# A change to a kernel

A Trainium2 kernel in raw Bass. Each change is traced through the code before it is run; then its result is given, and at the end why.

## The inputs

From the reference program:

~~~python
D_MODEL = 1024
BATCH = 1
SEQ = 512
DEPTH = 2
EPS = 1e-6
ROPE_THETA = 10000.0
NEG = -1e30
TINY = 1e-30
Q_BLOCK = 128
NSA_HEADS = 8
NSA_KV_GROUPS = 2
NSA_HEAD_DIM = 64
CMP_BLOCK = 32
CMP_STRIDE = 16
CMP_HIDDEN = 4 * NSA_HEAD_DIM
SLC_BLOCK = 64
SLC_TOPK = 16
N_LOCAL_FORCED = 2
FORCE_BONUS = 1e4
SLC_Q_BLOCK = 64
WINDOW = 512
MLA_HEADS = 8
MLA_Q_LORA = 256
MLA_KV_LORA = 128
MLA_NOPE = 64
MLA_ROPE = 32
MLA_V = 64
D_FF = 4 * D_MODEL
NSA_Q_COLS = NSA_HEADS * NSA_HEAD_DIM
NSA_KV_COLS = 2 * NSA_KV_GROUPS * NSA_HEAD_DIM
NSA_GATE_COLS = 3 * NSA_HEADS
IN_SPLITS = (NSA_Q_COLS, NSA_KV_COLS, NSA_KV_COLS, NSA_KV_COLS, NSA_GATE_COLS,
             MLA_Q_LORA, MLA_KV_LORA, MLA_ROPE, D_MODEL, D_MODEL)
IN_COLS = sum(IN_SPLITS)
kernel_name = 'hybrid_nsa_mla_gated_block'
_gather_bg = jax.vmap(jax.vmap(lambda t, i: t[i]))
_drawn_inputs = setup_inputs
def setup_inputs(seed: int = 0) -> dict:
    key = jax.random.key(seed)
    ks = jax.random.split(key, 20)
    L = DEPTH
    hd = NSA_HEAD_DIM
    def nrm(k, shape, scale):
        return jax.random.normal(k, shape, jnp.float32) * scale
    def gain(k, shape):
        return 1.0 + nrm(k, shape, 0.02)
    return {
        'x': nrm(ks[0], (BATCH, SEQ, D_MODEL), 1.0),
        'attn_norm': gain(ks[1], (L, D_MODEL)),
        'w_in': nrm(ks[2], (L, D_MODEL, IN_COLS), D_MODEL ** -0.5),
        'cmp_pe': nrm(ks[3], (L, 2, CMP_BLOCK, hd), 0.1),
        'cmp_w1': nrm(ks[4], (L, 2, CMP_BLOCK * hd, CMP_HIDDEN), (CMP_BLOCK * hd) ** -0.5),
        'cmp_w2': nrm(ks[5], (L, 2, CMP_HIDDEN, hd), CMP_HIDDEN ** -0.5),
        'nsa_w_o': nrm(ks[6], (L, NSA_Q_COLS, D_MODEL), NSA_Q_COLS ** -0.5),
        'mla_q_norm': gain(ks[7], (L, MLA_Q_LORA)),
        'mla_kv_norm': gain(ks[8], (L, MLA_KV_LORA)),
        'mla_w_uq': nrm(ks[9], (L, MLA_Q_LORA, MLA_HEADS * (MLA_NOPE + MLA_ROPE)), MLA_Q_LORA ** -0.5),
        'mla_w_ukv': nrm(ks[10], (L, MLA_KV_LORA, MLA_HEADS * (MLA_NOPE + MLA_V)), MLA_KV_LORA ** -0.5),
        'mla_w_o': nrm(ks[11], (L, MLA_HEADS * MLA_V, D_MODEL), (MLA_HEADS * MLA_V) ** -0.5),
        'w_out': nrm(ks[12], (L, D_MODEL, D_MODEL), D_MODEL ** -0.5),
        'mlp_norm': gain(ks[13], (L, D_MODEL)),
        'w_up': nrm(ks[14], (L, D_MODEL, D_FF), D_MODEL ** -0.5),
        'w_down': nrm(ks[15], (L, D_FF, D_MODEL), D_FF ** -0.5),
        'final_norm': gain(ks[16], (D_MODEL,)),
    }
def setup_inputs(seed=0):
    import zlib
    import numpy as np
    out = dict(_drawn_inputs(seed))
    spreads = {}
    factors = {'attn_norm': 8.0,
     'cmp_pe': 2.711,
     'mla_q_norm': 8.0,
     'mla_kv_norm': 8.0,
     'final_norm': 2.846}
    for name, (base, spread) in spreads.items():
        noise = np.random.default_rng([zlib.crc32(name.encode()), seed]).standard_normal(out[name].shape)
        drawn = base * np.exp(spread * noise) if base else spread * noise
        out[name] = jnp.asarray(drawn.astype(out[name].dtype))
    for name, factor in factors.items():
        out[name] = (out[name] * factor).astype(out[name].dtype)
    return out
~~~

## The kernel

This version passes the check below. Parts that the changes do not touch are left out, as marked.

~~~python
from contextlib import ExitStack
import concourse.bass as bass
from concourse import mybir
F32 = mybir.dt.float32
R32 = mybir.dt.float32r
BF16 = mybir.dt.bfloat16
ACT = mybir.ActivationFunctionType
ALU = mybir.AluOpType
AX = mybir.AxisListType
P = 128
L = 2
S = 512
D = 1024
KT = D // P
QT = S // P
HD = 64
HEADS = 8
PAIRS = HEADS // 2
N_CMP = (S - 32) // 16 + 1
NC = 32
EPS = 1e-6
TINY = 1e-30
NSA_SCALE = HD ** -0.5
MLA_SCALE = 96 ** -0.5
NGATE = 2 * KT
PREFIX = [("KC", 0), ("VC", 0), ("KS", 0), ("V", 0), ("KW", 0), ("V", 1), ("Q", 0), ("CQ", 0), ("Q", 1), ("CQ", 1),
          ("W1", 0), ("CQ", 2), ("W1", 1), ("Q", 2), ("W1", 2), ("MISC", 0), ("W1", 3), ("Q", 3), ("W1", 4), ("GATE", 0),
          ("W1", 5), ("GATE", 1), ("W2K", 0), ("GATE", 2), ("W1", 6), ("GATE", 3), ("W1", 7), ("GATE", 4), ("W2V", 0)]
FIRST_GATE, EARLY = 5, 12
DURING = [("GATE", i) for i in range(FIRST_GATE, EARLY)] + [("MLA", 0)] + [("GATE", i) for i in range(EARLY, NGATE)]
LATE = [("MLA", 1), ("MLA", 2), ("WA", 0), ("MLA", 3), ("WA", 1), ("WA", 2), ("WA", 3)]
UNITS = PREFIX + DURING + LATE
UNIT = {item: u for u, item in enumerate(UNITS)}
U_WB = len(UNITS)
U_OUT = U_WB + KT // 2
U_MLP = U_OUT + KT
QUARTERS = 4
U_QUARTER = 2 * KT
NU = U_MLP + QUARTERS * U_QUARTER
SMALL_UNITS = ("W1", "W2K", "W2V")
SMALL = [u for u, item in enumerate(UNITS) if item[0] in SMALL_UNITS]
BIG = [u for u in range(NU) if u not in SMALL]
SN = {u: n for n, u in enumerate(SMALL)}
BN = {u: b for b, u in enumerate(BIG)}
NS, NB = len(SMALL), len(BIG)
BN.update({NU + b: NB + b for b in range(2)})
SMALL_AT = {("Q", 1): [0], ("CQ", 1): [1], ("CQ", 2): [2], ("Q", 2): [3], ("MISC", 0): [4], ("Q", 3): [5], ("GATE", 0): [6],
            ("GATE", 1): [7], ("GATE", 2): [8], ("GATE", 3): [9]}
def earlier(u):
    if u in SN:
        return SMALL[SN[u] - 2] if SN[u] >= 2 else -1
    return BIG[BN[u] - 2] if BN[u] >= 2 else BN[u] - 2
WUSED0 = 2
NSA_JOBS = [(t, e, br, qt) for t in range(PAIRS) for e in range(2) for br in range(2) for qt in reversed(range(QT))]
MLA_JOBS = [(t, e, 0, qt) for t in range(PAIRS) for e in range(2) for qt in reversed(range(QT))]
JOBS = NSA_JOBS + MLA_JOBS
NJ, NSA_NJ = len(JOBS), len(NSA_JOBS)
NHP = NJ // QT
NHEAD = 2 * HEADS
PT_STEP = 384
PT_LEN = 3 * PT_STEP + S
LAG_SUM, LAG_T, LAG_SPLIT, LAG_PV, LAG_O = 2, 3, 4, 6, 7
STEPS = NJ + LAG_O + 2
# ... lines 64 to 73 stand in the diff
                    (("WA", 3), (96, 97, 98, 99))):
    for piece, i in enumerate(steps):
        FILL[i].append((item, piece))
FIRST_STEP = {item: min(i for i in FILL if (item, 0) in FILL[i]) for item in DURING + LATE}
LAST_STEP = {item: max(i for i in FILL if any(item == x for x, _ in FILL[i])) for item in DURING + LATE}
SPLIT_STEP = {}
for u in range(UNIT[DURING[0]] + 1, U_WB + 1):
    SPLIT_STEP[u] = max(FIRST_STEP[UNITS[u - 1]],
                        max([LAST_STEP.get(UNITS[v], -1) + 1 for v in BIG if v < u and (u - v) % 2 == 0], default=0))
def tile_of(item, piece):
    name, i = item
    if name == "MLA":
        return [("MQ", i, 0), ("MQ", i, 1), ("MK", i, 0), ("MV", i, 0)][piece]
    if name == "WA":
        return ("A", 2 * i + piece // 2)
    return item
def ends(item, piece):
    return not (item[0] == "GATE" and piece < PIECES - 1 or item[0] == "WA" and piece % 2 == 0)
FIRST_TILES = [("KC", 0), ("VC", 0), ("KS", 0), ("KW", 0), ("Q", 0), ("CQ", 0), ("Q", 1), ("CQ", 1), ("CQ", 2), ("Q", 2),
               ("CM", 0), ("MISC", 0), ("CB", 0), ("CB", 1), ("GT", 0), ("Q", 3), ("HT", 0), ("GATE", 0), ("GATE", 1),
               ("W2K", 0), ("GATE", 2), ("CS", 0), ("GATE", 3), ("CS", 1), ("GATE", 4), ("HT", 1), ("W2V", 0)]
ENDED = [(i, tile_of(*piece)) for i in range(STEPS) for piece in FILL[i] if ends(*piece)]
TILES = FIRST_TILES + [t for _, t in ENDED]
TILE = {t: g for g, t in enumerate(TILES)}
G_OUT = len(TILES)
G_MLP = G_OUT + KT
NG = G_MLP + QUARTERS * U_QUARTER
GFREE0 = KT + 4
EMPTY = {}
for i, t in ENDED:
    EMPTY[t] = max([i + 1] + list(EMPTY.values()))
EMPTY_AT = {i: [t for t in EMPTY if EMPTY[t] == i] for i in range(-2, STEPS + 1)}
BANK = {t: g % 4 for g, t in enumerate(FIRST_TILES)}
for t in (("HT", 1), ("W2V", 0), ("WT", 0), ("WT", 1)):
    BANK[t] = 5
shared = [t for _, t in ENDED if t[0] != "WT"]
for n, t in enumerate(shared):
    BANK[t] = (n + 1 + BANK["GATE", FIRST_GATE - 1]) % 2
LAST_BANKS = [0, 1, 4, 5]
BANKS = [BANK[t] for t in TILES] + [LAST_BANKS[n % 4] for n in range(NG - G_OUT)]
BEFORE = [max([h for h in range(g) if BANKS[h] == BANKS[g]],
              default=max([-len(LAST_BANKS)] + [h - NG for h in range(NG) if BANKS[h] == BANKS[g]])) for g in range(NG)]
LAST_T = [max(g for g, t in enumerate(FIRST_TILES) if BANK[t] == 2 + i) for i in range(2)]
ROPED = [("KC", 0), ("KS", 0), ("KW", 0), ("Q", 0), ("Q", 1), ("Q", 2), ("Q", 3)]
PR_ATTN, PR_MLP, PR_QN, PR_KVN, PR_PE, NPAR = 0, 8, 16, 18, 19, 51
QK_AFTER = [NSA_NJ // 2, NSA_NJ, NSA_NJ + 8, NSA_NJ + 16]
V_AFTER = [8, NSA_NJ // QT, NSA_NJ // QT + 2, NSA_NJ // QT + 4]
MHI, MLO = {}, {}
for i in range(STEPS):
    for t in EMPTY_AT[i] + EMPTY_AT[i - 1]:
        if (t[0] in ("MK", "MV")) == (t in EMPTY_AT[i]) and t[0] in ("MQ", "MK", "MV"):
            MHI[t] = len(MHI)
    for name, p in DURING + LATE:
        if name == "MLA" and p < 2:
            if FIRST_STEP[name, p] == i:
                MHI["PE", p] = len(MHI)
            if FIRST_STEP[name, p] == i - 1:
                MLO["PE", p] = len(MLO)
    for t in EMPTY_AT[i - 2]:
        if t[0] == "MQ":
            MLO[t] = len(MLO)
NMHI, NMLO = len(MHI), len(MLO)
AREA = 10240
class Chain:
    def __init__(self, eng, sem):
        self.eng, self.sem, self.n = eng, sem, 0
    def restart(self):
        self.eng.sem_clear(self.sem)
        self.n = 0
    def mark(self, ins):
        ins.then_inc(self.sem, 1)
        self.n += 1
    def wait(self):
        self.eng.wait_ge(self.sem, self.n)
def build(nc, units, units_n, params, x_in, tables, cf32, cmasks, gates_dram, out):
    ctx = ExitStack()
    with ctx:
        def sb(name, shape, dt):
            return ctx.enter_context(nc.sbuf_tensor(name, shape, dt))
        def bank(name):
# ... lines 154 to 443 left out
        def _(act):
# ... lines 445 to 468 left out
            with act.Fori(0, L) as l:
# ... lines 470 to 563 left out
                def compressed_exp(i):
                    act.wait_ge(s_kpe, l + 1)
                    act.wait_ge(s_cmax, l * 2 + (i + 1))
                    act.activation(F[:, 6 + i, :], F[:, 4 + i, :], ACT.Exp).then_inc(s_cexp, 1)
                def compressed_hi(gr):
                    act.wait_ge(s_cT, l * 2 + (gr + 1))
                    act.activation(pcT[:, gr, 0, :], g_tile(("WT", gr))[:, :], ACT.Copy).then_inc(s_cThi, 1)
# ... lines 571 to 586 left out
                    if n == 6:
                        act.wait_ge(s_wused, l * NU + (UNIT["GATE", NGATE - 1] + 1 + WUSED0))
                    act.activation(F[half_, 4 + 2 * (n % 2), :], O[n % 2][64:128, :], ACT.Copy)
                    act.activation(o_place(n, 0), O[n % 2][0:64, :], ACT.Copy).then_inc(s_ohi, 1)
                def gate_tanh(i):
                    emptied(("GATE", i))
                    act.activation(Y[:, i % 2, :], Y[:, i % 2, :], ACT.Tanh, scale=0.5).then_inc(s_ty, 1)
                def mla_begin(p):
                    act.wait_ge(s_scores, l * NJ + QK_AFTER[p])
                    if p < 2:
                        for e in range(2):
                            ins = act.activation(MK[64:128, p, e, 0, :], kpe[64:128, :], ACT.Copy)
                        ins.then_inc(s_mhi, 1)
                def mla_q(p, e):
                    emptied(("MQ", p, e))
                    act.activation(MQ[:, p % 2, e, 0, :], E[:, e, :], ACT.Copy).then_inc(s_mhi, 1)
                def mla_k(p):
                    act.wait_ge(s_mready, l * 12 + (3 * p + 3))
                    for e in range(2):
                        ins = act.activation(MK[0:64, p % 2, e, 0, :], g_tile(("MK", p, 0))[64 * e:64 * e + 64, :], ACT.Copy)
                    ins.then_inc(s_mhi, 1)
                def mla_v(p):
                    act.wait_ge(s_pv, l * NHP + V_AFTER[p])
                    act.wait_ge(s_wused, l * NU + (UNIT["MLA", p] + 1 + WUSED0))
                    src = g_tile(("MV", p, 0))[:, :].rearrange("p (a n) -> p a n", n=HD)
                    act.activation(MV[p % 2][:, :, :, 0:HD].rearrange("p t e n -> p (t e) n"), src, ACT.Copy)\
                        .then_inc(s_mhi, 1)
                act.wait_ge(s_par, l + 1)
                act.wait_ge(s_init, 4)
                root(l * 2)
                for u, item in enumerate(PREFIX):
                    name, i = item
                    if u in BN and item != ("GATE", FIRST_GATE - 1):
                        split_hi(l, BIG[BN[u] + 2])
                    if u == 0:
                        spread(l * 2)
                    if name == "VC":
                        copies(0)
                    if name == "KS":
                        blocks_hi(0)
                    if item == ("V", 0):
                        k_hi(0)
                        copies(1)
                    if name == "KW":
                        blocks_hi(1)
                    if item == ("V", 1):
                        v_hi()
                        k_hi(1)
                    if item == ("CQ", 0):
                        q_hi(0)
                    if item == ("CQ", 1):
                        q_hi(1)
                    if name == "CQ":
                        c_square(i)
                    if item == ("Q", 2):
                        c_root()
                    if name == "MISC":
                        q_hi(2)
                        swap_key()
                    if item == ("Q", 3):
                        nsa_gates()
                        hidden_copy(0)
                        hidden_tanh(0)
                    if item in ROPED:
                        swap(ROPED.index(item))
                    if item == ("GATE", 0):
                        q_hi(3)
                        hidden_hi(0)
                    if item == ("GATE", 2):
                        kc_hi()
                    if item == ("W1", 7):
                        hidden_copy(1)
                        hidden_tanh(1)
                    if name == "GATE":
                        gate_tanh(i)
                    for n in SMALL_AT.get(item, []):
                        split_hi(l, SMALL[n])
                act.wait_ge(s_cspread, l * 2 + 2)
                for i in range(STEPS):
                    if 0 <= i - LAG_SPLIT < NJ:
# ... lines 667 to 677 stand in the diff
                            compressed_hi(t[1])
                        if t[0] == "MK":
                            mla_k(t[1])
                        if t[0] == "MV":
                            mla_v(t[1])
                    for t in EMPTY_AT[i - 1]:
                        if t[0] == "GATE":
                            gate_tanh(t[1])
                        if t[0] == "MQ":
                            mla_q(t[1], t[2])
                    j = i - LAG_O
                    if 0 <= j < NJ and closes(j) is not None:
                        output_hi(j, closes(j))
                    for u in SPLIT_STEP:
                        if SPLIT_STEP[u] == i:
                            split_hi(l, u)
                    for p in range(PAIRS):
                        if FIRST_STEP["MLA", p] == i:
                            mla_begin(p)
                    if 10 <= i < 13:
                        c_hi(i - 10)
                for m in range(KT):
                    if m % 2 == 0:
                        split_hi(l, U_WB + m // 2 + 1)
                    act.wait_ge(s_mg, l * KT + (m + 1))
                    act.activation(H[:, 0, m, :], F[:, 6 + m % 2, :], ACT.Copy, scale=0.5).then_inc(s_mghi, 1)
                for m in range(KT):
                    split_hi(l, U_OUT + m + 1)
                    square(l * 2 + 1, m, l * NG + (G_OUT + m + 1 + GFREE0), par[:, PR_MLP + m:PR_MLP + m + 1])
                def up(f):
                    for m in range(KT):
                        split_hi(l, U_MLP + m + 1, f)
                        if isinstance(f, int) and m == 0:
                            root(l * 2 + 1)
                            spread(l * 2 + 1)
                        act.wait_ge(s_gfree, l * NG + f * U_QUARTER + (G_MLP + m + 1 + GFREE0))
                        act.activation(H[:, 0, m, :], Y[:, m % 2, :], ACT.Square).then_inc(s_hhi, 1)
                up(0)
                with act.Fori(0, QUARTERS - 1) as f:
                    for m in range(KT):
                        split_hi(l, U_MLP + KT + m + 1, f)
                    up(f + 1)
                for m in range(KT):
                    split_hi(l, NU - KT + m + 1)
                    square(l * 2 + 2, m, (l + 1) * NG + (GFREE0 - KT + m + 1), nextgain[:, m:m + 1])
                split_hi(l, NU + 1)
            root(L * 2)
            spread(L * 2)
        @block.vector
        def _(dve):
            chain = Chain(dve, s_dvec)
            def split_lo(l, u, f=0):
                split_rounded(dve, l, u, f)
                dve.tensor_tensor(wslot(u)[:, 1, :], staged(u), wslot(u)[:, 0, :], ALU.subtract)\
                    .then_inc(s_wlon[SN[u] % 2] if u in SN else s_wlo[BN[u] % 2], 1)
            def rest(out_ap, full, scale, hi):
                return dve.scalar_tensor_tensor(out_ap, full, scale, hi, ALU.mult, ALU.subtract)
            def norm_sum(n, m, gain):
                dve.wait_ge(s_sq, n * KT + (m + 1))
                if m == 0:
                    dve.tensor_copy(F[:, 2, :], F[:, 0, :]).then_inc(s_sqadd, 1)
                else:
                    dve.wait_ge(s_sqadd, n * KT + m)
                    dve.tensor_tensor(F[:, 2, :], F[:, 2, :], F[:, m % 2, :], ALU.add).then_inc(s_sqadd, 1)
                dve.wait_ge(s_xhi, n * KT + (m + 1))
                rest(xg[:, 1, m, :], x[:, m, :], gain, xg[:, 0, m, :]).then_inc(s_xlo, 1)
            def norm_diagonals(n):
                dve.wait_ge(s_rms, n + 1)
                dve.reciprocal(rc[:, 0, :], rc[:, 1, :]).then_inc(s_rec, 1)
                dve.wait_ge(s_const, 48)
                dve.wait_ge(s_rec, n + 1)
                dve.tensor_tensor(F[:, 3, :].rearrange("p (q n) -> p q n", q=QT), ident.unsqueeze(1).broadcast_to([P, QT, P]),
                                  rc[:, 0, :].unsqueeze(2).broadcast_to([P, QT, P]), ALU.mult).then_inc(s_diag, 1)
            dve.sem_inc(s_gfree, GFREE0)
            dve.memset(eps, EPS).then_inc(s_init, 1)
            dve.wait_ge(s_params, 16)
            split_lo(0, 0)
            for m in range(KT):
                if m == 4:
                    split_lo(0, 1)
# ... lines 758 to 760 left out
            with dve.Fori(0, L) as l:
# ... lines 762 to 886 left out
                def compressed_weights(i):
                    dve.wait_ge(s_cexp, l * 2 + (i + 1))
                    e4 = F[:, 6 + i, :].rearrange("p (q h n) -> p q h n", q=2, h=HEADS)
                    e3 = F[:, 6 + i, :].rearrange("p (a n) -> p a n", n=NC)
                    m4 = mask01[:, 2 * i:2 * i + 2, :].unsqueeze(2).broadcast_to([P, 2, HEADS, NC])
                    tot = small[:, 2 + i, 0:16]
                    chain.mark(dve.tensor_tensor(e4, e4, m4, ALU.mult))
                    chain.wait()
                    chain.mark(dve.tensor_reduce(tot, e3, AX.X, ALU.add))
                    chain.wait()
                    chain.mark(dve.tensor_scalar(tot, tot, TINY, None, ALU.max))
                    chain.wait()
                    chain.mark(dve.reciprocal(tot, tot))
                    chain.wait()
                    own(("GT", 0))
                    chain.mark(dve.tensor_tensor(tot.rearrange("p (q h) -> p q h", q=2),
                                                 tot.rearrange("p (q h) -> p q h", q=2),
                                                 gt[:, 2 * i:2 * i + 2, 0:HEADS], ALU.mult))
                    chain.wait()
                    dve.tensor_tensor(e3, e3, tot.unsqueeze(2).broadcast_to([P, 16, NC]), ALU.mult).then_inc(s_cw, 1)
                def compressed_lo(gr):
                    dve.wait_ge(s_cThi, l * 2 + (gr + 1))
                    dve.tensor_tensor(pcT[:, gr, 1, :], g_tile(("WT", gr))[:, :], pcT[:, gr, 0, :], ALU.subtract)\
# ... lines 910 to 958 left out
                    both = MV[p % 2][:, :, :, :].rearrange("p t e n -> p (t e) n")
                    dve.tensor_tensor(both[:, :, HD:P], src, both[:, :, 0:HD], ALU.subtract).then_inc(s_gfree, 1)
                chain.restart()
                dve.wait_ge(s_xlo, l * 16 + 8)
                dve.tensor_copy(nextgain[:, :], par_all[:, bass.ds(l * NPAR + NPAR, KT)])
                dve.tensor_copy(par[:, 0:PR_QN], par_all[:, bass.ds(l * NPAR, PR_QN)])
                dve.tensor_scalar(par[:, PR_QN:PR_KVN], par_all[:, bass.ds(l * NPAR + PR_QN, 2)], MLA_SCALE, None, ALU.mult)
                dve.tensor_copy(par[:, PR_KVN:NPAR], par_all[:, bass.ds(l * NPAR + PR_KVN, NPAR - PR_KVN)]).then_inc(s_par, 1)
                dve.wait_ge(s_par, l + 1)
                norm_diagonals(l * 2)
                for u, item in enumerate(PREFIX):
                    name, i = item
                    if u == 0:
                        split_lo(l, BIG[2])
                        dve.wait_ge(s_rs, l * 2 + 1)
                        dve.tensor_tensor(cosR, cosN, rs[:, :], ALU.mult)
                        dve.tensor_tensor(sinR, sinN, rs[:, :], ALU.mult).then_inc(s_tab, 1)
                    if item in ROPED:
                        cosines(ROPED.index(item))
                    if name == "VC":
                        evac(item, item, E[:, 0, :])
                    if name == "CQ":
                        if i == 0:
                            dve.wait_ge(s_cc, l * 2 + 2)
                        if i == 1:
                            dve.wait_ge(s_tb, l * 2 + 2)
                        evac(item, item, E[:, i, :])
                    if name == "MISC":
                        evac(item, item, E[:, 5, :])
                        key_products()
                    if item == ("GATE", 0):
                        hidden_lo(0)
                    if item == ("GATE", 2):
                        kc_lo()
                    if name == "GATE":
                        if i >= 2:
                            dve.wait_ge(s_gst[i % 2], l * (16 * KT) + 16 * (i // 2))
                        evac(item, item, Y[:, i % 2, :])
                    if 0 < u and u in BN and item != ("GATE", FIRST_GATE - 1):
                        split_lo(l, BIG[BN[u] + 2])
                    if name == "VC":
                        blocks(0)
                    if name == "KS":
                        blocks_lo(0)
                    if item == ("V", 0):
                        blocks(1)
                    if name == "KW":
                        blocks_lo(1)
                    if item == ("V", 1):
                        v_lo()
                    if item == ("CQ", 0):
                        q_lo(0)
                    if item == ("CQ", 1):
                        q_lo(1)
                    if item == ("W1", 2):
                        c_diagonals()
                    if name == "MISC":
                        q_lo(2)
                        key_sum()
                        for c in range(3):
                            c_norm(c)
                    if item == ("Q", 3):
                        nsa_gates()
                        hidden_sum(0)
                        hidden(0)
                    if item in ROPED:
                        rotated(ROPED.index(item))
                    if item == ("GATE", 0):
                        q_lo(3)
                    if item == ("W1", 7):
                        hidden_sum(1)
                        hidden(1)
                    if item in (("GATE", 3), ("GATE", 4)):
                        compressed_max(i - 3)
                    for n in SMALL_AT.get(item, []):
                        split_lo(l, SMALL[n])
                for i in range(STEPS):
                    if i < NJ:
                        max_of(i)
                    if i % 2 == 0 and 0 <= i - LAG_SUM < NJ:
# ... lines 1039 to 1047 stand in the diff
                        if name == "WT":
                            compressed_lo(t[1])
                        if name == "GATE":
                            dve.wait_ge(s_gst[t[1] % 2], l * (16 * KT) + 16 * (t[1] // 2))
                            evac(t, t, Y[:, t[1] % 2, :])
                        if name == "MQ":
                            mla_rotate(t[1], t[2])
                        if name == "MK":
                            mla_k(t[1])
                        if name == "MV":
                            mla_v(t[1])
                        if name == "A":
                            gated_half(t[1])
# ... lines 1061 to 1068 stand in the diff
                    dve.wait_ge(s_mghi, l * KT + (m + 1))
                    rest(H[:, 1, m, :], F[:, 6 + m % 2, :], 0.5, H[:, 0, m, :]).then_inc(s_mglo, 1)
                for m in range(KT):
                    if m % 2 == 0:
                        split_lo(l, U_WB + m // 2 + 1)
                        dve.wait_ge(s_first, l * 8 + (4 + m // 2 + 1))
                    else:
                        dve.wait_ge(s_wused, l * NU + (U_WB + m // 2 + 1 + WUSED0))
                    dve.wait_ge(s_gld[m % 4], l * 32 + 16 * (m // 4 + 1))
                    dve.scalar_tensor_tensor(F[:, 4 + m % 2, :], F[:, m % 4, :], 1.0, b_tile(m)[:, :], ALU.add, ALU.mult)\
                        .then_inc(s_mab, 1)
                    if m > 0:
                        merged_lo(m - 1)
                    dve.wait_ge(s_mab, l * KT + (m + 1))
                    own(("A", m))
                    dve.tensor_tensor(F[:, 6 + m % 2, :], F[:, 4 + m % 2, :], half_out[m], ALU.add).then_inc(s_mg, 1)
                merged_lo(KT - 1)
                for m in range(KT):
                    split_lo(l, U_OUT + m + 1)
                    dve.wait_ge(s_wused, l * NU + (U_OUT + m + 1 + WUSED0))
                    dve.tensor_tensor(x[:, m, :], x[:, m, :], last_tile(m)[:, :], ALU.add).then_inc(s_gfree, 1)
                    norm_sum(l * 2 + 1, m, par[:, PR_MLP + m:PR_MLP + m + 1])
                def up(f):
                    for m in range(KT):
                        split_lo(l, U_MLP + m + 1, f)
                        if isinstance(f, int) and m == 0:
                            norm_diagonals(l * 2 + 1)
                            dve.wait_ge(s_rs, l * 2 + 2)
                        dve.wait_ge(s_wused, l * NU + f * U_QUARTER + (U_MLP + m + 1 + WUSED0))
                        dve.scalar_tensor_tensor(Y[:, m % 2, :], last_tile(m)[:, :], 0.0, rs[:, :], ALU.max, ALU.mult)\
                            .then_inc(s_gfree, 1)
                        dve.wait_ge(s_hhi, l * (QUARTERS * KT) + f * KT + (m + 1))
                        dve.wait_ge(s_hsq, l * (QUARTERS * KT) + f * KT + (m + 1))
                        dve.tensor_tensor(H[:, 1, m, :], F[:, m % 2, :], H[:, 0, m, :], ALU.subtract).then_inc(s_hlo, 1)
                def down(f, k):
                    split_lo(l, U_MLP + KT + k + 1, f)
                    dve.wait_ge(s_wused, l * NU + f * U_QUARTER + (U_MLP + KT + k + 1 + WUSED0))
                    dve.tensor_tensor(x[:, k, :], x[:, k, :], last_tile(k)[:, :], ALU.add).then_inc(s_gfree, 1)
                up(0)
                with dve.Fori(0, QUARTERS - 1) as f:
                    for k in range(KT):
                        down(f, k)
                    up(f + 1)
                for k in range(KT):
                    down(QUARTERS - 1, k)
                    norm_sum(l * 2 + 2, k, nextgain[:, k:k + 1])
                split_lo(l, NU + 1)
            norm_diagonals(L * 2)
            dve.wait_ge(s_rs, L * 2 + 1)
            for m in range(KT):
                dve.scalar_tensor_tensor(final[m], x[:, m, :], par_all[:, L * NPAR + m:L * NPAR + m + 1], rs[:, :],
                                         ALU.mult, ALU.mult).then_inc(s_fin, 1)
        @block.tensor
        def _(pe):
            def three(dst, a, b, first, last):
                pe.matmul(dst, a(0), b(0), start=first, stop=False)
                pe.matmul(dst, a(0), b(1), start=False, stop=False)
                return pe.matmul(dst, a(1), b(0), start=False, stop=last)
            def wtile(u, k, width=P):
                return lambda c: wslot(u)[:, c, k * width:(k + 1) * width]
            def rows(t, k):
                return lambda c: t[:, c, k, :]
            def tile(dst, u, t, first=None):
                for k in range(KT):
                    if first is not None:
                        first(k)
                    ins = three(dst, wtile(u, k), rows(t, k), k == 0, k == KT - 1)
                ins.then_inc(s_wused, 1)
            def mean_square(n):
                pe.wait_ge(s_sqadd, n * KT + KT)
                for tt in range(QT):
                    ins = pe.matmul(SB[1][:, tt:tt + 1], F[:, 2, tt * P:(tt + 1) * P], ones[:, 0:1], start=True, stop=True)
                ins.then_inc(s_ms, 1)
            def spread(n):
                pe.wait_ge(s_diag, n + 1)
                pe.matmul(SB[0][:, :], ones[:, :], F[:, 3, :], start=True, stop=True).then_inc(s_spread, 1)
            pe.sem_inc(s_wused, WUSED0)
            with pe.Fori(0, L) as l:
                def unit(u):
                    split_done(pe, l, u)
# ... lines 1149 to 1232 left out
                def weights_T(gr):
                    free(("WT", gr))
                    pe.wait_ge(s_cw, l * 2 + 2)
                    for qt in range(QT):
                        cols = (qt % 2) * 256 + gr * P
                        ins = pe.transpose(g_tile(("WT", gr))[:, qt * P:(qt + 1) * P], F[:, 6 + qt // 2, cols:cols + P],
# ... lines 1239 to 1255 left out
                def gate(i, piece):
# ... lines 1257 to 1262 left out
                    if piece == PIECES - 1:
# ... lines 1264 to 1318 left out
                    dst = SB[i % 2]
                    if i >= 2:
                        pe.wait_ge(s_exp, l * NJ + (i - 1))
                    if i < NSA_NJ:
                        for c in range(2):
                            pe.matmul(dst[:, 0:w], QS[:, 2 * t + e, qt * P:w], KN[:, br, t // 2, c, 0:w],
                                      start=(c == 0), stop=False)
                    else:
                        if qt == QT - 1:
                            pe.wait_ge(s_mlo, l * NMLO + (MLO["MQ", t, e] + 1))
                            emptied(("MK", t, 0))
                        three(dst[:, 0:w], lambda c: MQ[:, t % 2, e, c, qt * P:w], lambda c: MK[:, t % 2, e, c, 0:w],
                              True, False)
                    pe.matmul(dst[:, qt * P:w], identb, causal, start=False, stop=True).then_inc(s_scores, 1)
                def turn(j):
                    pe.wait_ge(s_scl, l * NJ + (j + 1))
                    if j >= 2:
                        pe.wait_ge(s_plo, l * NJ + (j - 1))
                    else:
                        pe.wait_ge(s_gfree, l * NG + (LAST_T[j] + 1 + GFREE0))
                    for kt in range(JOBS[j][3] + 1):
                        ins = pe.transpose(TP[j % 2][:, kt * P:(kt + 1) * P], F[:, j % FR, kt * P:(kt + 1) * P], ident)
                    ins.then_inc(s_trans, 1)
                def values(j):
                    t, e, br, kt = JOBS[j]
                    nsa, slot = j < NSA_NJ, (j // QT) % 2
                    n = (0 if nsa else HEADS) + 2 * t + e
                    dst = O[n % 2]
                    opens = kt == QT - 1 and br == 0
                    pe.wait_ge(s_plo, l * NJ + (j + 1))
                    if opens and n == 1:
                        emptied(("WT", 1))
                    if opens and n >= 2:
                        pe.wait_ge(s_ofree, l * NHEAD + (n - 1))
                    if opens and not nsa and e == 0:
                        emptied(("MV", t, 0))
                    if nsa and br == 1 and kt == 0:
                        gr, b = t // 2, 2 * (t % 2) + e
                        emptied(("WT", gr))
                        for c in range(2):
                            pe.matmul(dst[:, :], vblk[:, gr, b, :], pcT[:, gr, c, :], start=False, stop=False,
                                      skip_group_check=True)
                    v = VN[:, kt, br, t // 2, :] if nsa else MV[t % 2][:, kt, e, :]
                    for c in range(2):
                        ins = pe.matmul(dst[:, kt * P:S], v, PT[:, slot, c, kt * S:(kt + 1) * S - kt * P],
                                        start=opens and c == 0, stop=closes(j) is not None and c == 1,
                                        skip_group_check=True)
                    if kt == 0:
                        ins.then_inc(s_pv, 1)
                def nsa_half(i, piece):
                    u, m = UNIT["WA", i], 2 * i + piece // 2
                    if piece == 0:
                        unit(u)
                        pe.wait_ge(s_olo, l * NHEAD + HEADS)
                    if piece % 2 == 0:
                        free(("A", m))
                    for k in (2 * (piece % 2), 2 * (piece % 2) + 1):
                        ins = three(g_tile(("A", m))[:, :], wtile(u, 4 * (m % 2) + k), rows(on if k < 3 else xg, k),
                                    k == 0, k == 3)
                    if piece % 2 == 1:
                        ins.then_inc(s_first if m % 2 == 0 else s_wused, 1)
                def between(item, piece):
                    name, i = item
                    if name == "GATE":
                        gate(i, piece)
                    elif name == "MLA":
                        mla(i, piece)
                    elif name == "WA":
                        nsa_half(i, piece)
                    else:
                        weights_T(i)
                pe.wait_ge(s_vlo, l + 1)
                pe.wait_ge(s_kl, l * 2 + 2)
                pe.wait_ge(s_rlo, l * 4 + 4)
                for i in range(STEPS):
                    if i < NJ:
                        scores(i)
                    if 0 <= i - LAG_PV < NJ:
                        values(i - LAG_PV)
                    if 0 <= i - LAG_T < NJ:
# ... lines 1399 to 1405 stand in the diff
                pe.wait_ge(s_olo, l * NHEAD + NHEAD)
                for m in range(KT):
                    u = U_WB + m // 2
                    if m % 2 == 0:
                        unit(u)
                    if m >= 4:
                        pe.wait_ge(s_mab, l * KT + (m - 3))
                    for k in range(4):
                        ins = three(b_tile(m)[:, :], wtile(u, 4 * (m % 2) + k), rows(xg, 4 + k), k == 0, k == 3)
                    ins.then_inc(s_first if m % 2 == 0 else s_wused, 1)
                for m in range(KT):
                    unit(U_OUT + m)
                    pe.wait_ge(s_gfree, l * NG + (BEFORE[G_OUT + m] + 1 + GFREE0))
                    tile(last_tile(m)[:, :], U_OUT + m, H,
                         (lambda k: pe.wait_ge(s_mglo, l * KT + (k + 1))) if m == 0 else None)
                def up(f):
                    for m in range(KT):
                        u = U_MLP + m
                        split_done(pe, l, u, f)
                        pe.wait_ge(s_gfree, l * NG + f * U_QUARTER + (G_MLP + m + 1 + GFREE0 - 4))
                        before = None
                        if isinstance(f, int) and m == 0:
                            before = lambda k: pe.wait_ge(s_xlo, l * 16 + (8 + k + 1))
                        if isinstance(f, int) and m == 1:
                            before = lambda k: spread(l * 2 + 1) if k == 5 else None
                        tile(last_tile(m)[:, :], u, xg, before)
                        if isinstance(f, int) and m == 0:
                            mean_square(l * 2 + 1)
                def down(f):
                    for m in range(KT):
                        u = U_MLP + KT + m
                        split_done(pe, l, u, f)
                        pe.wait_ge(s_gfree, l * NG + f * U_QUARTER + (G_MLP + KT + m + 1 + GFREE0 - 4))
                        tile(last_tile(m)[:, :], u, H,
                             (lambda k: pe.wait_ge(s_hlo, l * (QUARTERS * KT) + f * KT + (k + 1))) if m == 0 else None)
                up(0)
                with pe.Fori(0, QUARTERS - 1) as f:
                    down(f)
                    up(f + 1)
                down(QUARTERS - 1)
            mean_square(L * 2)
            spread(L * 2)
def _columns(w, cols):
    import numpy as np
    w = w[:, cols]
    return np.ascontiguousarray(w.reshape(-1, P, w.shape[1]).transpose(1, 0, 2)).reshape(P, -1)
def _units(w):
    import numpy as np
    r = np.arange
    slabs = np.zeros((L * NB + 2, P, 1024), np.float32)
    narrow = np.zeros((L * NS + 2, P, 1024), np.float32)
    for l in range(L):
        wi, w1, w2 = w["w_in"][l], w["cmp_w1"][l], w["cmp_w2"][l]
        def put(u, slab):
            dst = narrow[l * NS + SN[u]] if u in SN else slabs[l * NB + BN[u]]
            dst[:, :slab.shape[1]] = slab
        for t in range(4):
            put(UNIT["Q", t], _columns(wi, r(128 * t, 128 * t + 128)))
        put(UNIT["KS", 0], _columns(wi, r(768, 896)))
        put(UNIT["KW", 0], _columns(wi, r(1024, 1152)))
        v = _columns(wi, np.concatenate([r(896, 1024), r(1152, 1280)]))
        put(UNIT["V", 0], v[:, 0:1024])
        put(UNIT["V", 1], v[:, 1024:2048])
        put(UNIT["KC", 0], _columns(wi, r(512, 640)))
        put(UNIT["VC", 0], _columns(wi, r(640, 768)))
        put(UNIT["MISC", 0], _columns(wi, np.concatenate([r(1280, 1304), r(1264, 1304), r(1688, 1720), r(1704, 1720), r(1688, 1704)])))
        for t in range(2):
            put(UNIT["CQ", t], _columns(wi, r(1304 + 128 * t, 1432 + 128 * t)))
        put(UNIT["CQ", 2], _columns(wi, r(1560, 1688)))
        for i in range(2 * KT):
            put(UNIT["GATE", i], _columns(wi, r(1720 + 128 * i, 1848 + 128 * i)))
        for kind in range(2):
            slab = _columns(w1[kind], r(256))
            for i in range(4):
                put(UNIT["W1", 4 * kind + i], slab[:, 1024 * i:1024 * i + 1024])
        put(UNIT["W2K", 0], _columns(w2[0], np.concatenate([r(64), r(64)])))
        put(UNIT["W2V", 0], _columns(w2[1], r(64)))
        for p in range(PAIRS):
            head = np.concatenate([r(96), r(80, 96), r(64, 80)])
            uq = _columns(w["mla_w_uq"][l], np.concatenate([192 * p + head, 192 * p + 96 + head]))
# ... lines 1486 to 1497 left out
def _params(w):
    import numpy as np
    cols = []
    for l in range(L):
        for name in ("attn_norm", "mlp_norm", "mla_q_norm", "mla_kv_norm"):
            cols.append(w[name][l].reshape(-1, P).T)
        for kind in range(2):
            cols.append(w["cmp_pe"][l, kind].reshape(16, P).T)
    cols.append(w["final_norm"].reshape(-1, P).T)
# ... lines 1507 to 1544 left out
~~~

## The check

Each version is built for the chip and then run in the instruction-level simulator with its race detector on. The run must end, and the outputs must be finite and agree with the reference within bounds. A version can fail by a data race, a semaphore race, a deadlock, NaN or inf, wrong values, a read of memory that it has not written, or a refusal by the build. The simulator fills memory that was never written with NaN and refuses most reads of bytes that still belong to an earlier tile.

## Change 1, to the kernel above

~~~diff
--- before.py
+++ after.py
@@ -64,10 +64,10 @@
 FR = 4
 PIECES = 4
 FILL = {i: [] for i in range(STEPS)}
-FILL[6].append((("WT", 0), 0))
-FILL[8].append((("WT", 1), 0))
+FILL[8].append((("WT", 0), 0))
+FILL[10].append((("WT", 1), 0))
 for n in range(len(DURING) * PIECES):
-    at = n + n // PIECES if n < 3 * PIECES else 14 + (n - 3 * PIECES) * 6 // 5
+    at = n // 2 if n < PIECES else n - 1 + n // PIECES if n < 3 * PIECES else 14 + (n - 3 * PIECES) * 6 // 5
     FILL[at].append((DURING[n // PIECES], n % PIECES))
 for item, steps in ((("MLA", 1), (65, 66, 67, 71)), (("MLA", 2), (73, 74, 75, 78)), (("WA", 0), (76, 77, 79, 80)),
                     (("MLA", 3), (81, 82, 83, 86)), (("WA", 1), (84, 85, 87, 88)), (("WA", 2), (90, 91, 93, 94)),
@@ -667,11 +667,11 @@
                         probs_hi(i - LAG_SPLIT)
                     if i < NJ:
                         exps(i)
-                    if i < 2:
-                        compressed_exp(i)
-                    if i == 1:
+                    if i == 0:
                         hidden_hi(1)
-                    if i == 3:
+                    if i in (1, 3):
+                        compressed_exp(i // 2)
+                    if i == 4:
                         vc_hi()
                     for t in EMPTY_AT[i]:
                         if t[0] == "WT":
@@ -1039,9 +1039,9 @@
                         sums_of(i - LAG_SUM)
                     if 0 <= i - LAG_SPLIT < NJ:
                         probs_lo(i - LAG_SPLIT)
-                    if i == 1:
+                    if i == 0:
                         hidden_lo(1)
-                    if i == 3:
+                    if i == 4:
                         vc_lo()
                     for t in EMPTY_AT[i]:
                         name = t[0]
@@ -1061,8 +1061,8 @@
                     j = i - LAG_O
                     if 0 <= j < NJ and closes(j) is not None:
                         output_lo(closes(j))
-                    if i in (2, 4):
-                        compressed_weights(i // 2 - 1)
+                    if i in (3, 6):
+                        compressed_weights(i // 3 - 1)
                     if 11 <= i < 14:
                         c_lo(i - 11)
                 def merged_lo(m):
@@ -1399,7 +1399,7 @@
                         turn(i - LAG_T)
                     if i == 0:
                         hidden_T(1)
-                    if i == 2:
+                    if i == 3:
                         compressed_values()
                     for piece in FILL[i]:
                         between(*piece)
~~~

### Trace

1. The diff, hunk by hunk.
 - FILL: `("WT", 0)` moves from step 6 to 8 and `("WT", 1)` from 8 to 10. The first three DURING gates get new steps. This feeds ENDED, TILES, TILE, EMPTY, BANK, BEFORE, FIRST_STEP, LAST_STEP and SPLIT_STEP.
 - ACT loop: `hidden_hi(1)` 1→0; `compressed_exp` at 0,1→1,3 (F[:, 4..7]); `vc_hi` 3→4.
 - DVE loop: `hidden_lo(1)` 1→0; `vc_lo` 3→4.
 - DVE: `compressed_weights` at 2,4→3,6 (F[:, 6..7], `small`, `s_cw`).
 - PE: `compressed_values` 2→3 (tile `("W2V", 0)`, bank 5).

2. FILL by hand. n=0..3 (GATE 5) gives n//2 = 0,0,1,1. n=4..7 (GATE 6) gives n-1+n//4 = 4,5,6,7. n=8..11 (GATE 7) gives 9,10,11,12. n=12 gives 14 as before. The old ends of gates 5, 6, 7 were steps 3, 8, 13; the new ends are 1, 7, 12. ENDED now begins (1,GATE 5), (7,GATE 6), (8,WT 0), (10,WT 1), (12,GATE 7).

3. Tile numbers. FIRST_TILES has 27 entries: CS 0 = 21, GATE 3 = 22, CS 1 = 23, GATE 4 = 24, HT 1 = 25, W2V = 26. Then GATE 5 = 27, GATE 6 = 28, WT 0 = 29, WT 1 = 30, GATE 7 = 31. EMPTY is GATE 5: 2, GATE 6: 8, WT 0: 9, WT 1: 11, GATE 7: 13. Before the change GATE 5 had EMPTY 4.

4. Banks. `shared` excludes WT and keeps its order, so GATE 5 has bank (0+1+0)%2 = 1 and GATE 6 bank 0. GATE 5's predecessor in bank 1 is CS 0 (21), whose consumer `compressed_max(0)` is in the DVE prefix at GATE 3. Can GATE 5 start sooner for lack of a free bank? Its first piece was already at step 0, so nothing there is new. WT 0 follows W2V in bank 5 and WT 1 follows WT 0.

5. Weight slots. SPLIT_STEP[30] = max(0, nothing) = 0, guarded through GATE 4, whose pieces are in the prefix. SPLIT_STEP[31] = max(FIRST_STEP GATE 6 = 4, LAST_STEP GATE 5 + 1 = 2) = 4. Both follow the last use of the slot. This closes on the formula.

6. WT timing. `weights_T` waits `s_cw >= l * 2 + 2`; the second `compressed_weights` is DVE step 6, and PE uses it at step 8. PE first reads pcT in `values(7)` at step 13 behind `emptied(("WT", gr))`; `compressed_lo(0)` is DVE step 9. `values(8)`, which opens head 1, is PE step 14 behind `emptied(("WT", 1))`, filled at DVE step 11. `output_hi` writes F 4 at step 14 and F 6 at step 22, after the transposes at PE steps 8 and 10. Head 1's output depends on `s_pv` from PE, later than `weights_T` in its program. No fault here.

7. `compressed_exp(0)` at ACT step 1 feeds DVE step 3; `compressed_exp(1)` at ACT step 3 comes before its use at DVE step 6. Both wait `s_cexp`. No cycle from these calls alone.

8. `hidden_hi(1)` at ACT step 0 follows PE `hidden_T(1)` at step 0; `hidden_lo(1)` is DVE step 0. PE's `scores(0)` has no wait on exps since i < 2. Does this close a loop? PE step 0 needs only prefix results, so no.

9. The order of counts now. `s_gfree` is one count numbered by tile: `s_gfree, l * NG + (BEFORE[...] + 1 + GFREE0)`, and EMPTY is built with a running maximum so releases stay in TILES order. That maximum covers only ENDED tiles; HT 1 and W2V are placed by hand. Old DVE order: HT 1 at step 1, W2V (`vc_lo`) at step 3, GATE 5 evac at step 4, giving 26, 27, 28. New DVE order: HT 1 at step 0, GATE 5 evac at step 2, W2V at step 4. GATE 5's release lands as count 27, and count 28 is reached only by `vc_lo`.

10. Who needs count 28? ACT runs `for t in EMPTY_AT[i - 1]: if t[0] == "GATE": gate_tanh(t[1])`, so `gate_tanh(5)` is at ACT step 3, and its first line is `emptied(("GATE", i))`. The bodies of `emptied` and `evac` are left out; by the numbering of TILE and the printed `s_gfree` waits, `emptied` for tile 27 asks for l*NG + 28 + GFREE0. At that point the DVE has supplied 27 at most.

11. Can the missing increment arrive? It is due from `vc_lo`, DVE step 4, the fp32 remainder of what `vc_hi` copies, as in every hi/lo pair here (`compressed_lo` waits `s_cThi`). `vc_hi` is now ACT step 4, behind `gate_tanh(5)` of step 3 in ACT's own stream. The Trainium skill's PSUM page describes the ScalarE and VectorE queues as strict FIFO, so `vc_hi` cannot pass the blocked wait. The next DVE tile release, GATE 6 at step 8, lies behind `vc_lo` too. The ring is: ACT step 3 waits for the DVE step 4 release; DVE step 4 waits for ACT step 4.

12. Does another early stop or a lucky count break this? `s_wused` is numbered by unit as well: W2V is 28, GATE 5 is 29. PE now finishes GATE 5 at step 1 and `compressed_values` at step 3. If the latter supplies W2V's increment, the GATE 5 evac at DVE step 2 waits for PE step 3. PE step 3 runs `turn(0)` first, needing `s_scl`, which follows `sums_of(0)` at DVE step 2, before the EMPTY_AT loop, so this wait seems satisfiable. It also leaves W2V's own count reachable by GATE 5's increment, a second misnumbering. Neither adds a tile release. In layer 0 the `s_gfree` count starts at GFREE0 plus zero, with no spare.

13. Forecast: the WT move, slot reuse and bank reuse hold. The swapped release order of W2V and GATE 5 makes ACT's `gate_tanh(5)` wait on an increment that its own later `vc_hi` must enable, on every schedule in the first layer. A hang is expected first; the possible `s_wused` mix-up ranks below it. The remaining doubt is the omitted bodies of `emptied` and `vc_lo`.

Verdict before the run: it deadlocks (chance of passing: 8 in 100).

### Result

The version deadlocked.

~~~text
DeadlockException: Deadlock detected!
simulate(): machine quiescent with 28 timeline(s) still parked — deadlock:
  core 0 I-10135: parked on SemWait { wait: SyncWait { sync_type: semaphore, id: 116, ant_name: Some("s_wlo1"), wait_mode: sem_ge_reg, wait_value: None, wait_reg: Some("SP_tmp_321") }, receive_overhead_ns: 0 }
  core 0 I-1997: parked on SemWait { wait: SyncWait { sync_type: semaphore, id: 119, ant_name: Some("s_gfree"), wait_mode: sem_ge_reg, wait_value: None, wait_reg: Some("Activation_tmp_1994") }, receive_overhead_ns: 8 }
  core 0 I-4102: parked on SemWait { wait: SyncWait { sync_type: semaphore, id: 186, ant_name: Some("s_phi"), wait_mode: sem_ge_reg, wait_value: None, wait_reg: Some("DVE_tmp_4052") }, receive_overhead_ns: 7 }
  core 0 I-6716: parked on SemWait { wait: SyncWait { sync_type: semaphore, id: 187, ant_name: Some("s_plo"), wait_mode: sem_ge_reg, wait_value: None, wait_reg: Some("PE_tmp_6646") }, receive_overhead_ns: 29 }
[cut]
~~~

## Trying a fix

Steps 9 to 12 found it: ACT's s_gfree park fits gate_tanh(5). DVE's s_phi park fits probs_lo(0), ahead of vc_lo; PE's s_plo fits turn(2). The line with n // 2 is at fault. GATE 5 must end after compressed_values, restoring both s_wused and s_gfree orders.

~~~diff
--- before.py
+++ after.py
@@ -68,5 +68,5 @@
 FILL[10].append((("WT", 1), 0))
 for n in range(len(DURING) * PIECES):
-    at = n // 2 if n < PIECES else n - 1 + n // PIECES if n < 3 * PIECES else 14 + (n - 3 * PIECES) * 6 // 5
+    at = n if n < PIECES else n - 1 + n // PIECES if n < 3 * PIECES else 14 + (n - 3 * PIECES) * 6 // 5
     FILL[at].append((DURING[n // PIECES], n % PIECES))
 for item, steps in ((("MLA", 1), (65, 66, 67, 71)), (("MLA", 2), (73, 74, 75, 78)), (("WA", 0), (76, 77, 79, 80)),
~~~

GATE 5 now ends at PE step 3, after compressed_values in that step, and is emptied at DVE step 4, after vc_lo. Counts 28 and 29 of both unit and tile order then match. SPLIT_STEP[31] stays 4. All other moves of the change remain, so the risk is a fault the hang hid: the later WT tiles, the use of F[:, 6..7], or a wait in a left-out body. Chance of passing: 88 in 100.

The patched version passed the check.

The run confirms that the deadlock is gone; on a chip the patched version was not run. The patch cures the fault by restoring release order. It gives up gate 5's earlier pieces, back at steps 0 to 3. Not "Counts 28 and 29 of both": those are unit numbers; the tiles are 26 and 27. The `s_wused` order rests on left-out lines. Earlier `compressed_values`, `vc_hi` and `vc_lo` could serve instead.

## Why change 1 failed

The rule is from the code: `s_gfree` is one count numbered by tile, so a count that a wait asks for is reached at its tile's release only if the releases of all earlier tiles have come, or a later one stands in for each that is missing. Before the change, `vc_lo` at DVE step 3 preceded gate 5's `evac` at step 4.

A chip would hang too: the ring is made of waits in program order, and the Trainium skill's hang page names unsatisfiable semaphore waits as a cause.

The trace in hindsight. The forecast was right, and steps 9 to 11 decided it. Step 11 is incomplete: it runs the ring through `vc_hi`, but DVE parks earlier, in `probs_lo(0)`, which waits for ACT's `probs_hi(0)` of the same step 4. Steps 10 and 11 rested on the left-out bodies of `emptied` and `vc_lo`; the parks and the passing run support them. Step 12's swapped `s_wused` order rests on the left-out `compressed_values` and was not shown by the run. In the patched version that call precedes gate 5's last piece.

To carry over. When a schedule edit moves work whose releases feed one count numbered by tile, list the releases in the releasing engine's program order, hand-placed tiles included, and compare them with the tile numbers. Then check what the waiting engine still owes behind that wait.
